# A change to a kernel

A Trainium2 kernel in raw Bass. Each change is traced through the code before it is run; then its result is given, and at the end why.

## The inputs

From the reference program:

~~~python
D_MODEL = 2048
BATCH = 1
SEQ = 256
DEPTH = 1
GRID_W = 64
CTX_LEN = 256
Q_BLOCK = 128
HEAD_DIM = 128
BRANCH_W = 512
N_BRANCHES = 4
MIX_W = N_BRANCHES * BRANCH_W
A_HEADS = 4
A_KV_HEADS = 2
B_HEADS = 4
NA_KH = 8
NA_KW = 16
C_HEADS = 4
C_KV_HEADS = 2
WINDOW = 128
D_HEADS = 4
MLA_KV_RANK = 512
MLA_NOPE = 128
MLA_ROPE = 64
MLA_V = 128
MLA_QK = MLA_NOPE + MLA_ROPE
ROPE_THETA = 10000.0
EPS = 1e-6
IN_SPLITS = (
    A_HEADS * HEAD_DIM, A_KV_HEADS * HEAD_DIM, A_KV_HEADS * HEAD_DIM, BRANCH_W,
    B_HEADS * HEAD_DIM, B_HEADS * HEAD_DIM, B_HEADS * HEAD_DIM, BRANCH_W,
    C_HEADS * HEAD_DIM, C_KV_HEADS * HEAD_DIM, C_KV_HEADS * HEAD_DIM, BRANCH_W,
    D_HEADS * MLA_QK, MLA_KV_RANK, MLA_ROPE, BRANCH_W,
)
IN_COLS = sum(IN_SPLITS)
PLE_DIM = 256
SSM_HEAD_DIM = 64
SSM_INNER = D_MODEL
SSM_HEADS = SSM_INNER // SSM_HEAD_DIM
SSM_GROUPS = 4
SSM_STATE = 128
SSM_CONV = 4
SSM_CHUNK = 128
SSM_HPG = SSM_HEADS // SSM_GROUPS
ATT_HEAD_DIM = 64
FFN_CONV = 3
def setup_inputs(seed=0):
    out = dict(first_inputs(seed))
    for name, value in second_inputs(seed + 1).items():
        if name != "x":
            out[name + "_2"] = value
    return out
def setup_inputs(seed=0):
    import zlib
    import numpy as np
    out = dict(_drawn_inputs(seed))
    spreads = {}
    factors = {'ctx': 3.539,
     'norm_g': 8.0,
     'b_ada': 8.0,
     'a_q_g': 8.0,
     'a_k_g': 8.0,
     'b_q_g': 8.0,
     'b_k_g': 8.0,
     'b_rpb': 8.0,
     'c_q_g': 8.0,
     'c_k_g': 8.0,
     'c_sink': 8.0,
     'd_q_g': 8.0,
     'd_k_g': 8.0,
     'd_kv_g': 8.0,
     'd_w_uk': 6.962,
     'attn_norm_g_2': 3.142,
     'conv_b_2': 28.072,
     'd_skip_2': 200.0,
     'ssm_norm_g_2': 37.776,
     'q_norm_g_2': 67.683,
     'k_norm_g_2': 8.0,
     'sinks_2': 200.0,
     'ffn_norm_g_2': 13.317,
     'ffn_conv_b_2': 13.267,
     'ple_norm_g_2': 200.0,
     'ple_post_g_2': 200.0}
    for name, (base, spread) in spreads.items():
        noise = np.random.default_rng([zlib.crc32(name.encode()), seed]).standard_normal(out[name].shape)
        drawn = base * np.exp(spread * noise) if base else spread * noise
        out[name] = __import__('jax').numpy.asarray(drawn.astype(out[name].dtype))
    for name, factor in factors.items():
        out[name] = (out[name] * factor).astype(out[name].dtype)
    return out
~~~

## The kernel

This version passes the check below. Parts that the changes do not touch are left out, as marked.

~~~python
from contextlib import ExitStack
import numpy as np
import concourse.bass as bass
from concourse import mybir
F32 = mybir.dt.float32
FR = mybir.dt.float32r
I32 = mybir.dt.int32
ALU = mybir.AluOpType
ACT = mybir.ActivationFunctionType
AX = mybir.AxisListType.X
P = 128
D = 2048
NT = 2
KD = D // P
EPS = 1e-6
NEG = -1e30
# ... lines 17 to 21 left out
W = 512
# ... lines 23 to 28 left out
PCW = 2624
JOBS2 = ([(5152, 512, "T"), (5120, 32, "N")] + [(c, 512, "T") for c in range(5664, 8224, 512)]
# ... lines 31 to 37 stand in the diff
    c[:, K_ID:K_ID + P] = np.eye(P)
    c[0::32, K_SEL] = 1.0
    c[1::32, K_SEL + 1] = 1.0
    up = i[None, :] <= i[:, None]
    c[:, K_CMASK:K_CMASK + P] = np.where(up, 0, NEG)
    c[:, K_CMASK + P:K_CMASK + 2 * P] = np.where(up.T, 0, NEG)
    qc, kc = (i % 64)[:, None], np.arange(64)[None, :]
    cs = np.clip(qc - 8, 0, 48)
    c[:, K_BMASK:K_BMASK + 64] = np.where((kc >= cs) & (kc < cs + 16), 0, NEG)
    for off, n in ((K_ROPEH, 64), (K_ROPER, 32)):
        f = n // 2
        inv = (np.float32(10000.0) ** (-np.arange(f, dtype=np.float32) / np.float32(f))).astype(np.float32)
        for t in range(NT):
            tok = t * P + i
            ang = np.concatenate([(tok // 64).astype(np.float32)[:, None] * inv,
                                  (tok % 64).astype(np.float32)[:, None] * inv], axis=1)
            c[:, off + 2 * n * t:off + 2 * n * t + n] = np.cos(ang)
            c[:, off + 2 * n * t + n:off + 2 * n * (t + 1)] = np.sin(ang)
# ... lines 56 to 62 stand in the diff
class Chain:
    def __init__(self, eng, sem):
        self.eng, self.sem, self.n, self.extra = eng, sem, 0, None
# ... lines 66 to 75 left out
def bcast(ap, *dims):
    return ap.to_broadcast([P, *dims])
def build(nc, a, out):
    ctx = ExitStack()
    with ctx:
        BASE = 16512
        def at(name, off, shape, dt=F32):
            return nc.alloc_sbuf_tensor_at(name, list(shape), dt, offset=BASE + 4 * off)
        def sem(name):
            return ctx.enter_context(nc.semaphore(name))
        raw = at("raw", 0, [P, RING, 1024])
        whi = at("whi", 4096, [P, RING, 1024], FR)
        wlo = at("wlo", 8192, [P, RING, 1024], FR)
        XHL = at("xhl", 12288, [P, 2, 15360], FR)
        XH, XL = XHL[:, 0, :], XHL[:, 1, :]
        TMP = at("tmp", 51032, [P, 2, 512])
        ID = at("ident", 52056, [P, P])
        COLS = at("cols", 52184, [P, 256])
        SEL = at("sel", 52440, [P, 2])
        ST = at("st", 52576, [P, 632])
# ... lines 96 to 98 left out
        ADA = [at(f"ada_ring{i}", o, [P, 1024]) for i, o in enumerate(
            (24576, 25600, 26624, 37888, 38912, 39936, 40960, 41984, 49984, 48448, 47104))]
        GW = [at(f"gate_w{i}", o, [P, 1024]) for i, o in enumerate((40960, 47936))]
        GACC = [at(f"gate_acc{i}", o, [P, W]) for i, o in enumerate((41984, 48960, 22528, 25152))]
        GLO = [at(f"gate_acc_low{i}", o, [P, W], FR) for i, o in enumerate((41984, 48960, 22528, 25152))]
        GHI = [at(f"gate_acc_high{i}", o, [P, W], FR) for i, o in enumerate((40960, 41472, 47936, 48448))]
        ONE32, ONE32R = at("ones_wide", 49472, [P, 32]), at("ones_wide_r", 49504, [P, 32], FR)
# ... lines 106 to 148 left out
        XST = at("xs_t", 43008, [P, NT, D])
        XDT = at("x_dt", 27648, [P, NT, D])
# ... lines 151 to 157 stand in the diff
        KC2 = at("const2", 50000, [P, 5 * P])
        FRQ = at("freq", 50640, [P, 8])
# ... lines 160 to 165 left out
        IDR = at("ident_r", 41984, [P, P], FR)
        MKR = at("swa_mask_r", 42112, [P, 256], FR)
        KDUP = [at(f"k_dup{t}", o, [P, 8, P]) for t, o in enumerate((4096, 7168))]
# ... lines 169 to 176 left out
        PXH, PXL = at("p_hi", 49152, [P, 512], FR), at("p_lo", 49664, [P, 512], FR)
        PE_ = at("pe", 37888, [P, NT, D])
        PG = at("ple_gain", 35840, [P, D])
        SG = at("sig", 23040, [P, NT, 512])
        bank = [ctx.enter_context(nc.psum_tensor(f"bank{i}", [P, 512], F32)) for i in range(8)]
# ... lines 182 to 187 stand in the diff
                                           for o in (296, 360, 456, 848 - 64, 520, 584))
        ANG, ANG_K = ST[:, 544:560], ST[:, 560:576]
# ... lines 190 to 194 left out
        DT_EA, CS, DL, NSINK = S2[:, 424:456], S2[:, 648:744], S2[:, 744:776], S2[:, 264:296]
# ... lines 196 to 238 left out
        s_dt_v, s_dt_a, s_cs = sem("dt_vector"), sem("dt_scalar"), sem("cumsum_psum")
        y_init = sem("y_init")
# ... lines 241 to 248 stand in the diff
        rb_ps, rb_ready, xb_ready = sem("root_rows_psum"), sem("root_rows"), sem("conv_input")
        s_ang, s_sin = sem("angles"), sem("sines")
# ... lines 251 to 276 left out
        N_END = N_PG + 32
        R_X, R_KV, R_O1, R_IN2, R_O2, R_PP, R_UP, R_PG = 0, 16, 20, 28, 36, 52, 53, 61
# ... lines 279 to 285 stand in the diff
            return bank[u % 2] if u < 32 else bank[(0, 1, 4, 5)[u % 4]]
        def pt_copies(u, by_dve):
            dve = sum(v <= u for v in PT_BY_DVE)
# ... lines 289 to 299 left out
        def ada_tile(n):
            part, i, g = n // 8 % 2, n // 16, n % 8
            return a["w_ada"][256 * g:256 * g + 256, part * D + i * W:part * D + (i + 1) * W]
        GATE_AT = {n: (g,) for g, n in enumerate([10, 12, 14, 16] + list(range(32, 48)) + [56, 58, 60, 62]
# ... lines 304 to 333 left out
        for n, (jj, g) in enumerate(IN1_ORDER):
# ... lines 335 to 511 left out
        def _(g):
# ... lines 513 to 559 left out
            g.dma_start(RTAB[:, :], a["const"][:, K_ROPEH:K_ROPEH + 256]).then_inc(s_tabh, 16)
# ... lines 561 to 569 left out
            for o, name in enumerate(("d_q_g", "d_k_g")):
                g.dma_start(G1D[:, 192 * o:192 * o + 192], a[name][0].partition_broadcast(P)).then_inc(s_tab, 16)
            g.dma_start(RTABD[:, :], a["const"][:, K_ROPER:K_ROPER + 128]).then_inc(s_tab, 16)
            g.dma_start(BMK[:, :], a["const"][:, K_BMASK:K_BMASK + 64]).then_inc(s_tab, 16)
            g.dma_start(SNK1[:, 0:4], a["c_sink"][0].partition_broadcast(P)).then_inc(s_tab, 16)
            g.dma_start(CM[:, :], a["const"][:, K_CMASK:K_CMASK + 256]).then_inc(s_tab, 16)
# ... lines 576 to 582 left out
            for t in range(NT):
                for r in range(2):
                    for h in range(4):
                        row = rpb_dram[0, (h * 7 + 3 - 2 * t - r) * P + 63:(h * 7 + 3 - 2 * t - r) * P + 64]
                        src = bass.AP(row.tensor, row.offset, [[4 * 7 * P - 1, 64], [P, 4], [1, 64]])
                        g.dma_start(BM[64 * r:64 * r + 64, t, h, :, :], src).then_inc(s_bm, 16)
            roots(SSQ["D"] + 8, 16, 192)
            g.wait_ge(o_done, 32)
# ... lines 591 to 596 stand in the diff
                               (128, "q_norm_g_2", 64), (192, "k_norm_g_2", 64)):
                g.dma_start(S2[:, o:o + n], a[name][0].partition_broadcast(P)).then_inc(s_t5, 16)
            g.dma_start(POS[:, :], a["positions_2"]).then_inc(s_t5, 16)
            roots_h()
            g.wait_ge(evac, J_IN2)
# ... lines 602 to 607 stand in the diff
            g.wait_ge(seg_ps, 16)
            g.dma_start(H[:, :, :], h_dram).then_inc(s_h, 16)
# ... lines 610 to 627 left out
        def _(act):
            own = Chain(act, a_own)
            def hi(n, slot, size, count):
# ... lines 631 to 633 left out
                nc.scalar.activation(whi[:, slot, 0:size], raw[:, slot, 0:size], ACT.Copy).then_inc(hi_ready, 1)
# ... lines 635 to 637 left out
            def copy(dst, src):
                return nc.scalar.activation(dst, src, ACT.Copy)
# ... lines 640 to 653 left out
            def one_round(first, k):
                r, (_, pieces, place) = first + k, ROUNDS[first][k]
                act.wait_ge(tr, r + 1)
                if pieces[0][3] is not None and r % 2 == 1:
                    if r >= 2:
                        act.wait_ge(xl_ready, r - 1)
                    for c0, c1, scale, shift in pieces:
                        ins = nc.scalar.activation(TMP[:, 1, c0:c1], round_bank(r)[:, c0:c1], ACT.Identity, scale=scale,
                                                   bias=shift)
                    own(ins)
                    copy(XH[:, place:place + 512], TMP[:, 1, :]).then_inc(xh_ready, 1)
                    return
                for c0, c1, scale, shift in pieces:
                    dst, src = (PXH if first == R_PP else XH)[:, place + c0:place + c1], round_bank(r)[:, c0:c1]
                    if scale is None:
                        ins = copy(dst, src)
                    elif shift is None:
                        ins = nc.scalar.activation(dst, src, ACT.Copy, scale=scale)
                    else:
                        ins = nc.scalar.activation(dst, src, ACT.Identity, scale=scale, bias=shift)
# ... lines 674 to 688 left out
            def groups(first, todo, b0=6):
                for k, (src, dst) in enumerate(todo, first):
# ... lines 691 to 695 left out
                    copy(dst, b).then_inc(ht_copied, 1)
# ... lines 697 to 707 left out
            def copy_pt(u, buf):
# ... lines 709 to 711 left out
                copy(buf[:, u % 2, :], bank[2 + u % 2][:, :]).then_inc(pt_copied, 1)
            act.dma_start(CROW[0:16, :], a["c"].rearrange("a (k p) -> (a k) p", p=P)).then_inc(s_rows, 16)
            act.dma_start(CROW[16:32, :], a["c_ctx"].rearrange("(k p) -> k p", p=P)).then_inc(s_rows, 16)
            act.dma_start(ID[:, :], a["const"][:, K_ID:K_ID + P]).then_inc(s_start, 16)
            act.dma_start(SEL[:, :], a["const"][:, K_SEL:K_SEL + 2]).then_inc(s_start, 16)
# ... lines 717 to 719 left out
            nc.scalar.activation(CE[0:32, :], CROW[0:32, :], ACT.Tanh, scale=0.5).then_inc(se_exp, 1)
            for k in range(4):
# ... lines 722 to 731 left out
                if k == 1:
                    act.sem_inc(s_xsq, 1)
            for n in range(N_ADA):
                if n % 8 == 7:
# ... lines 736 to 739 left out
                    copy(MOD[:, j % 4, :], bank[4][:, :]).then_inc(evac, 1)
# ... lines 741 to 768 left out
            def gate_exp(m, k):
                act.wait_ge(sums, k)
                nc.scalar.activation(SQ[:, :].rearrange("p (t n) -> p t n", t=NT),
                                     PX[:, :, GCOL[m]:GCOL[m] + 512], ACT.Tanh, scale=0.5).then_inc(se_exp, 1)
# ... lines 773 to 778 left out
            for c in range(4):
                act.wait_ge(gw_used, 32)
                copy(GHI[c][:, :], GACC[c][:, :]).then_inc(s_ghi, 1)
# ... lines 782 to 830 left out
            def out_in2(j):
# ... lines 832 to 835 left out
                if kind == "N":
                    copy(DTF[0:32, :], b[0][0:32, 0:256]).then_inc(dt_rows, 1)
                    return
                if kind == "F":
                    for i in range(4):
                        ins = copy(xbc((c - 2048) // P + i), b[i][:, 256:512].rearrange("p (a n) -> p a n", a=1))
                    ins.then_inc(low_copied, 1)
                    return
                for t in range(NT):
# ... lines 845 to 850 left out
                    ins = nc.scalar.activation(dst, b[t][:, 0:w], ACT.Copy, scale=ST[:, 40 + t:41 + t])
                ins.then_inc(evac, 1)
            def later_in2(j, back):
                c, w, kind = JOBS2[j - J_IN2]
                if w == 32 and back == 3:
                    act.wait_ge(dt_t, 1)
                    for t in range(NT):
                        ins = nc.scalar.activation(DTR[:, t, :], banks_of(j)[1][:, 32 * t:32 * t + 32], ACT.Copy,
                                                   scale=ST[:, 40 + t:41 + t])
                    ins.then_inc(evac, 1)
                if j == J_IN2 and back == 4:
                    act.wait_ge(rb_ps, 1)
                    copy(RB[:, :], bank[2][:, 0:256]).then_inc(rb_ready, 1)
                if w == 32 and back == 5:
                    act.wait_ge(s_dt_v, 1)
                    own(nc.scalar.activation(DT_E, DT_T, ACT.Exp))
                    nc.scalar.activation(DT_EA, S2[:, 32:64], ACT.Exp)
# ... lines 868 to 872 left out
                if c < 2048 and back == 3:
# ... lines 874 to 876 left out
                    nc.scalar.activation(ZE[:, :, :], Z[:, :, c:c + W], ACT.Tanh, scale=0.5).then_inc(se_exp, 1)
                if kind == "F" and back == 5:
                    q = (c - 2048) // W
                    act.wait_ge(xb_ready, q + 1)
                    if q >= 2:
                        act.wait_ge(cv_used, q - 1)
                    for i in range(4):
                        k = 4 * q + i
                        ins = nc.scalar.activation(CV[:, q % 2, i:i + 1, :], xbc(k), ACT.Identity,
                                                   scale=COLS[:, 200 + k:201 + k], bias=COLS[:, 80 + k:81 + k])
# ... lines 887 to 896 left out
            def decay(b):
                act.wait_ge(seg_ps, b + 1)
                if b >= 3:
                    act.wait_ge(y_mm, b - 2)
# ... lines 901 to 906 stand in the diff
                    nc.scalar.activation(E1, CS[:, 32:64], ACT.Exp).then_inc(s_dt_a, 1)
# ... lines 908 to 911 left out
                if i in (22, 23):
                    for k in (2 * i - 44, 2 * i - 43):
                        act.wait_ge(st_ps, k + 1)
                        copy(PREV[:, k * W:(k + 1) * W], bank[(2, 3, 6, 7)[k]][:, :]).then_inc(st_ready, 1)
# ... lines 916 to 922 left out
            def qk_copy(k):
                act.wait_ge(ht, HT_Q + k + 1)
                b = bank[4 + k % 2][:, :].rearrange("p (a c) -> p a c", a=2)
                if k < 8:
                    copy(Q_GROUPS[k][1], b).then_inc(ht_copied, 1)
                else:
                    g = k - 8
                    copy(KT2[:, 2 * g:2 * g + 2, :], b).then_inc(ht_copied, 1)
            def y_square(k):
# ... lines 932 to 935 left out
                    own(ins)
# ... lines 937 to 957 stand in the diff
                         KV2[:, t, 0:512].rearrange("p (h d) -> p h d", h=8)).then_inc(kdup_ready, 1)
# ... lines 959 to 961 left out
                if b == 11:
                    act.wait_ge(z_done, 4)
                    copy(IDR[:, :], ID[:, :])
                    copy(MKR[:, 0:256], KC2[:, 0:256]).then_inc(s_mr, 1)
# ... lines 966 to 982 left out
            def out_pp(j):
                b, c = PP_BANKS[j - J_PP], (j - J_PP) * W
                act.wait_ge(tile_used, N_PP + j - J_PP + 1)
                for t in range(NT):
                    ins = copy(PE_[:, t, c:c + W], bank[b[t]][:, :])
# ... lines 988 to 1001 left out
            def low_half(b4, used):
                act.wait_ge(tile_used, used)
                for f in range(4):
                    ins = copy(UX[:, f, :], b4[f][:, 256:512])
                ins.then_inc(low_copied, 1)
            for n in range(N_UP + 2, N_UP + 16):
# ... lines 1008 to 1012 left out
                if n == N_UP + 15:
                    act.wait_ge(g_ready, 1)
                    nc.scalar.activation(EG[:, :, :], AG[:, :, :], ACT.Tanh, scale=0.5).then_inc(e_ready, 1)
            with act.Fori(0, 10) as i:
                for k in range(16):
# ... lines 1018 to 1022 left out
                    if k == 8:
                        act.wait_ge(ff_ready, i + 1)
                        copy(XH[:, bass.ds(i * 1024 + 4096, 1024)].rearrange("p (c t) -> p c t", c=4),
# ... lines 1026 to 1028 left out
                    if k == 15:
                        act.wait_ge(g_ready, i + 2)
                        act.wait_ge(ff_lo, i + 1)
                        nc.scalar.activation(EG[:, :, :], AG[:, :, :], ACT.Tanh, scale=0.5).then_inc(e_ready, 1)
# ... lines 1033 to 1037 left out
            copy(XH[:, 14336:15360].rearrange("p (c t) -> p c t", c=4), EG[:, :, :]).then_inc(ff_hi, 1)
# ... lines 1039 to 1066 left out
            for t in range(NT):
# ... lines 1068 to 1071 left out
                nc.scalar.activation(SG[:, t, :], banks_of(J_PG + 3)[t][:, :], ACT.Tanh,
                                     scale=ST[:, 42 + t:43 + t]).then_inc(se_exp, 1)
        @block.vector
        def _(dve):
            own = Chain(dve, v_own)
            tt_, ts_, stt = nc.vector.tensor_tensor, nc.vector.tensor_scalar, nc.vector.scalar_tensor_tensor
            def lo(n, slot, size):
                dve.wait_ge(hi_ready, n + 1)
                tt_(wlo[:, slot, 0:size], raw[:, slot, 0:size], whi[:, slot, 0:size].bitcast(F32),
                    ALU.subtract).then_inc(lo_ready, 1)
# ... lines 1082 to 1102 left out
            def one_round(first, k):
# ... lines 1104 to 1111 left out
                if pieces[0][3] is not None:
                    tt_(XL[:, place:place + 512], TMP[:, r % 2, :], XH[:, place:place + 512].bitcast(F32),
                        ALU.subtract).then_inc(xl_ready, 1)
# ... lines 1115 to 1178 left out
            dve.sem_inc(s_cols, 1)
            def mod_columns(i):
# ... lines 1181 to 1188 left out
                dve.sem_inc(s_bb, 1)
# ... lines 1190 to 1204 left out
            def gate_tile(g):
# ... lines 1206 to 1213 left out
                dve.sem_inc(gw_used, 1)
            def gate_low(c):
                dve.wait_ge(s_ghi, c + 1)
                tt_(GLO[c][:, :], GACC[c][:, :], GHI[c][:, :].bitcast(F32), ALU.subtract).then_inc(s_glo, 1)
# ... lines 1218 to 1244 left out
            def negmax(u, nh, width, scale, masked, nsink):
# ... lines 1246 to 1251 left out
                if nsink is None:
                    ts_(NM[:, u % 4, 0:nh], MX[:, u % 4, 0:nh], -scale, None, ALU.mult).then_inc(nm_ready, 1)
                    return
                own(stt(NM[:, u % 4, 0:nh], MX[:, u % 4, 0:nh], -scale, nsink, ALU.mult, ALU.min))
                tt_(MX[:, u % 4, 0:nh], NM[:, u % 4, 0:nh], nsink, ALU.subtract).then_inc(nm_ready, 1)
# ... lines 1257 to 1286 left out
            def attend1(first, end, begun=False):
# ... lines 1288 to 1290 left out
                for u in range(first, end):
# ... lines 1292 to 1307 left out
                    if u in (15, 22):
                        key_rope(u // 16, 1)
                        dve.sem_inc(kd_ready, 1)
# ... lines 1311 to 1314 left out
            def later_in1(j, back):
                jj = j - J_IN1
                if jj in QKV_JOBS:
# ... lines 1318 to 1324 left out
                    if back == 5:
                        head_squares(m, 2)
                        head_squares(m, 3)
                        dve.sem_inc(sums, 1)
# ... lines 1329 to 1334 left out
                    if back == 12:
                        head_scale(m, 2)
                        head_scale(m, 3)
                        dve.sem_inc(hd_ready, 1)
                if jj == 11:
# ... lines 1340 to 1343 left out
                    if back == 6:
                        dve.sem_inc(s_dq, 1)
# ... lines 1346 to 1352 left out
                    if back == 12:
                        dve.sem_inc(hd_ready, 1)
                if jj in GATE_JOBS and back == 5:
                    gate(GATE_JOBS[jj], 2 + MIX.index(GATE_JOBS[jj]))
                if jj == 13:
# ... lines 1358 to 1361 left out
                    if back == 6:
                        dve.sem_inc(sums, 1)
                    if back == 9:
                        dve.wait_ge(rstd, 5)
                        for tt in range(4):
                            ins = ts_(LATENT[tt], LATENT[tt], ST[:, 36 + tt:37 + tt], None, ALU.mult)
# ... lines 1368 to 1383 left out
            for t in range(NT):
                v = BM[:, t].rearrange("p h r c -> p (h r) c")
                ins = stt(v, v, 1.0 / S128, over_heads(BMK[:, :], 16), ALU.mult, ALU.add)
            own(ins)
            own(ts_(SNK1[:, 4:8], SNK1[:, 0:4], -1.0, None, ALU.mult))
            def later_kv(j, back):
                if j == J_KV and back == 3:
# ... lines 1391 to 1393 left out
                    dve.sem_inc(sums, 1)
# ... lines 1395 to 1421 left out
            def normalize(src, col, parts, dst):
                for k in parts:
                    c = k * W
                    for t in range(NT):
                        ins = ts_(dst[:, t, c:c + W], src[:, t, c:c + W], ST[:, col + t:col + t + 1], None, ALU.mult)
                    ins.then_inc(xn_ready, 1)
            def dt_part(back):
                if back == 3:
                    dve.wait_ge(s_t5, 9 * 16)
                    dve.wait_ge(evac, J_IN2 + 2)
                    own(tt_(DT_V, DTR, S2[:, 0:32].rearrange("p (a h) -> p a h", a=1).to_broadcast([P, NT, 32]),
                            ALU.add))
                    own(ts_(DT_T, DT_V, -1.0, None, ALU.mult))
                    tt_(DT_T, DT_T, DT_V, ALU.min).then_inc(s_dt_v, 1)
                    own(nc.vector.tensor_copy(POSF, POS[:, :]))
                    for t in range(NT):
                        ins = ts_(ANG_[:, t, :], FRQ[:, :], POSF[:, t:t + 1], None, ALU.mult)
                    own(ins)
                if back == 4:
                    own(ts_(ANG_K, ANG, 1.0 / (2 * np.pi), None, ALU.mult))
                    own(nc.vector.tensor_copy(ANG_I, ANG_K))
                    own(nc.vector.tensor_copy(ANG_K, ANG_I))
                    for part in (6.28125, 0.0019350051879882812, 3.019915981956753e-07):
                        own(stt(ANG, ANG_K, -part, ANG, ALU.mult, ALU.add))
                if back == 5:
                    own(ts_(ANG, ANG, 3.1415925, -3.1415925, ALU.min, ALU.max))
                    own(ts_(ANG2, ANG, -1.0, None, ALU.mult))
                    own(tt_(ANG2, ANG2, ANG, ALU.min))
                    ts_(ANG2, ANG2, float(np.pi / 2), None, ALU.add).then_inc(s_ang, 1)
# ... lines 1451 to 1458 stand in the diff
                heads = [q3[t][:, 8 * k:8 * k + 8, :] if k < 4 else heads3(KV2[:, t, 0:512], 8) for t in range(NT)]
# ... lines 1460 to 1477 left out
                if back == 8:
# ... lines 1479 to 1482 left out
                    if k == 4:
                        dve.sem_inc(qk_ready, 1)
            def later_in2(j, back):
# ... lines 1486 to 1490 left out
                if c < 2048 and back == 4:
                    dve.wait_ge(se_exp, 6 + c // W)
                    own(silu_from_tanh(ZE[:, :, :], Z[:, :, c:c + W]))
                    dve.sem_inc(z_done, 1)
# ... lines 1495 to 1497 left out
                if back == 3:
# ... lines 1499 to 1503 left out
                    dve.sem_inc(evac, 1)
                if back == 4:
# ... lines 1506 to 1509 left out
                    dve.sem_inc(xb_ready, 1)
                if back in (6, 7, 8):
# ... lines 1512 to 1514 left out
                    for i in range(4):
# ... lines 1516 to 1518 left out
                        ins = stt(y[:, tap:256], x[:, 0:256 - tap], wt, y[:, tap:256], ALU.mult, ALU.add)
# ... lines 1520 to 1523 left out
                if back == 11:
                    dve.wait_ge(cve_ready, q + 1)
                    own(stt(xbc(4 * q, 4), CVE[:, q % 2], 1.0, CV[:, q % 2], ALU.add, ALU.mult))
                    dve.sem_inc(cv_used, 1)
                    if q == 5:
                        dve.sem_inc(hd_ready, 1)
            for n in range(N_IN2 + 2, N_IN2 + 5):
                split(n)
            one_round(R_IN2, 6)
            one_round(R_IN2, 7)
# ... lines 1534 to 1544 stand in the diff
                tt_(heads3(Y[:, t, :], 32), heads3(XST[:, t, :], 32), b32(S2[:, 64:96]), ALU.mult).then_inc(y_init, 1)
            def states_step(i):
                if i == 3:
# ... lines 1548 to 1553 stand in the diff
                if i == 15:
                    dve.wait_ge(ht_copied, HT_XS + 9)
                    own(x_dt(0))
                if i == 17:
                    dve.wait_ge(s_dt_a, 2)
                    tt_(heads3(XDEC[:, :], 32), heads3(XDT[:, 0, :], 32), b32(DEC), ALU.mult).then_inc(xd_ready, 1)
                if i in (18, 20):
                    t = (i - 18) // 2
# ... lines 1562 to 1572 stand in the diff
                if i in (25, 26, 28, 29):
                    k = (25, 26, 28, 29).index(i)
# ... lines 1575 to 1577 left out
                    own(tt_(heads3(YO[:, :], 8), heads3(bank[(2, 3, 6, 7)[k]][:, :], 8), b32(E1[:, 8 * k:8 * k + 8]),
                            ALU.mult))
                    own(tt_(Y[:, 1, k * W:(k + 1) * W], Y[:, 1, k * W:(k + 1) * W], YO[:, :], ALU.add))
                    dve.sem_inc(yo_done, 1)
                if i == 30:
                    x_dt(1).then_inc(xd_ready, 1)
# ... lines 1584 to 1592 left out
                tt_(yv, yv, Z[:, t, g4 * W:(g4 + 1) * W], ALU.mult).then_inc(y_out, 1)
            for b in range(16):
# ... lines 1595 to 1602 stand in the diff
                    add_y(b // 2 - 1)
            def scores2(u):
# ... lines 1605 to 1607 left out
            def output2(u):
# ... lines 1609 to 1611 left out
                tt_(q3[t][:, heads[0]:heads[-1] + 1:2, :], heads3(bank[6 + u % 2][:, 0:64 * nh], nh),
                    b32(RS[:, u % 4, 0:nh]), ALU.mult).then_inc(o_done, 1)
# ... lines 1614 to 1616 left out
            for u in range(32, 56):
# ... lines 1618 to 1625 left out
                if 38 <= u < 46:
# ... lines 1627 to 1630 left out
                    ts_(yv, yv, ST[:, 120 + k:121 + k], None, ALU.mult).then_inc(y_scaled, 1)
# ... lines 1632 to 1657 left out
            def whole(b4, count):
# ... lines 1659 to 1662 left out
                dve.sem_inc(evac, 1)
            def conv3(acc, chunk, part):
                def tap(k, i):
                    x, y = UX[:, i, :], acc[:, i, :]
                    wt = FC[:, bass.ds(chunk + ((2 - k) * 88 + i), 1)]
                    if k == 0:
                        return ts_(y, x, wt, FC[:, bass.ds(chunk + (264 + i), 1)], ALU.mult, ALU.add)
                    return stt(y[:, k:256], x[:, 0:256 - k], wt, y[:, k:256], ALU.mult, ALU.add)
                i = 2 * (part // 2)
                if part % 2 == 0:
# ... lines 1673 to 1679 left out
            def after_up(pair, part):
                if part == -1:
                    whole(UB, 6 + 2 * pair + 2)
                elif part < 4:
                    conv3(AU, pair * 4 + 44, part)
                if part == 4:
                    dve.wait_ge(e_ready, pair + 1)
                    own(stt(EG[:, :, :], EG[:, :, :], 1.0, AG[:, :, :], ALU.add, ALU.mult))
                if part == 5:
                    stt(EG[:, :, :], EG[:, :, :], 0.5, AU[:, :, :], ALU.mult, ALU.mult).then_inc(ff_ready, 1)
            def low_product(pair, place):
                dve.wait_ge(ff_hi, pair + 1)
                sl = bass.ds(place, 1024) if not isinstance(place, int) else slice(place, place + 1024)
                tt_(XL[:, sl].rearrange("p (c t) -> p c t", c=4), EG[:, :, :],
                    XH[:, sl].bitcast(F32).rearrange("p (c t) -> p c t", c=4), ALU.subtract).then_inc(ff_lo, 1)
            def after_gate(pair, part):
# ... lines 1696 to 1699 left out
                if part == 3:
                    dve.sem_inc(g_ready, 1)
# ... lines 1702 to 1747 left out
            def out_pg(j):
# ... lines 1749 to 1752 left out
                stt(H[:, :, c:c + W], SG[:, :, :], 0.5, H[:, :, c:c + W], ALU.mult, ALU.add).then_inc(evac, 1)
            phase(N_PG, N_END - 1, out_pg, begin=N_PG + 5)
            embedding(J_PG + 3)
            for t in range(NT):
# ... lines 1757 to 1759 left out
                stt(h, s, 0.5, h, ALU.mult, ALU.add).then_inc(evac, 1)
        @block.tensor
        def _(pe):
            mm = nc.tensor.matmul
# ... lines 1764 to 1913 left out
            nc.tensor.transpose(bank[4][:, 0:32], CROW[0:32, :], ID[0:32, 0:32]).then_inc(s_ct, 1)
# ... lines 1915 to 1927 left out
            for n in range(N_ADA):
# ... lines 1929 to 1938 left out
                if n == 4:
                    pe.wait_ge(s_ctx, 9 * 16)
                    nc.tensor.transpose(bank[5][:, 0:108], G1[0:108, :], ID[0:108, 0:108])
                    nc.tensor.transpose(bank[5][:, 128:256], G2[:, :], ID[:, :]).then_inc(s_colp, 1)
# ... lines 1943 to 1965 left out
            def scores1(u):
# ... lines 1967 to 1972 left out
                ins = mm(bank[u % 2][:, :], QTS[m][:, h, t * P:(t + 1) * P], key_cols(m, j), start=True,
                         stop=m != "D")
                if m == "D":
                    ins = mm(bank[u % 2][:, :], QTRD[0:64, h, t * P:(t + 1) * P], KTR[0:64, j, :], start=False,
                             stop=True)
                ins.then_inc(sc_done, 1)
            def values1(u):
# ... lines 1980 to 1983 left out
                for blk in range(4):
                    ins = mm(output_bank(u)[:, 0:P], PT[:, u % 2, blk * P:(blk + 1) * P], value1(m, h, blk),
# ... lines 1986 to 2037 left out
                token_major(kv_banks(j), 4, 2, 2 * g, 3, 512, 0, 512, n % RING, c0=1).then_inc(tile_used, 1)
# ... lines 2039 to 2054 stand in the diff
                if u >= 36:
                    pe.wait_ge(ex_done, u - 2)
                nh, w = len(heads), 256 if t else P
                for v in (u, u + 1):
                    mm(score_bank(v)[:, :].rearrange("p (h k) -> p h k", h=nh), IDR[:, :],
                       MKR[:, 256 - w:256].rearrange("p (h k) -> p h k", h=1).to_broadcast([P, nh, w]), start=True,
                       stop=False)
                for i in range(nh):
                    for v in (u, u + 1):
                        h = UNITS2[v - 32][1][i]
                        q = 64 * (h % 2)
                        ins = mm(score_bank(v)[:, i * w:(i + 1) * w], QT2[q:q + 64, h // 2, t * P:(t + 1) * P],
# ... lines 2067 to 2069 left out
            def states_step(i):
                if i == 1:
                    pe.wait_ge(s_dt_v, 2)
                    pe.wait_ge(evac, J_IN2 + 12)
# ... lines 2074 to 2079 stand in the diff
                if i == 8:
                    pe.wait_ge(cv_used, 5)
                if 4 <= i < 13:
                    groups(HT_XS + i - 4, XS_GROUPS[i - 4:i - 3])
# ... lines 2084 to 2089 stand in the diff
                                     XBB[:, 4 + g, t * P:(t + 1) * P], start=True, stop=True)
                        ins.then_inc(cb_ps, 1)
                if i in (21, 24):
                    for k in range(4):
                        if i == 21:
                            if k == 0:
                                pe.wait_ge(cb_ready, 2)
                                pe.wait_ge(ht_copied, HT_XS + 9)
                                pe.wait_ge(xd_ready, 1)
                            mm(bank[(2, 3, 6, 7)[k]][:, :], BT[:, k, :], XDEC[:, k * W:(k + 1) * W], start=True,
                               stop=True).then_inc(st_ps, 1)
                        else:
                            if k == 0:
                                pe.wait_ge(st_ready, 4)
                            mm(bank[(2, 3, 6, 7)[k]][:, :], XBB[:, 4 + k, P:2 * P], PREV[:, k * W:(k + 1) * W],
                               start=True, stop=True).then_inc(yo_ps, 1)
# ... lines 2106 to 2111 stand in the diff
            pe.wait_ge(xd_ready, 2)
            for b in range(16):
                t, h0 = b // 8, 4 * (b % 8)
                pe.wait_ge(m_ready, b + 1)
                if b % 2 == 0 and b >= 4:
                    pe.wait_ge(y_out, b // 2 - 1)
                for i in range(4):
                    c = 64 * ((h0 + i) % 8)
                    ins = mm(bank[6 + (b // 2) % 2][:, c:c + 64], m_ring(b)[:, i, :],
                             XDT[:, t, (h0 + i) * 64:(h0 + i + 1) * 64], start=True, stop=True)
                ins.then_inc(y_mm, 1)
                if b == 14:
                    pe.wait_ge(seg_e, 14)
# ... lines 2125 to 2127 left out
                if 4 <= b < 10:
                    for k in (2 * b - 8, 2 * b - 7):
# ... lines 2130 to 2136 left out
                        for i, src in enumerate((Q_GROUPS + K_GROUPS)[k][0]):
                            ins = nc.tensor.transpose(bank[4 + k % 2][:, i * P:(i + 1) * P], src, ID[:, :])
# ... lines 2139 to 2141 left out
            def values2(u):
# ... lines 2143 to 2148 left out
                for i, h in enumerate(heads):
                    for blk in range(nb):
                        c = (i * nb + blk) * P
                        v = 512 + (h // 4) * 64
                        ins = mm(bank[6 + u % 2][:, i * 64:(i + 1) * 64], PT2[:, u % 2, c:c + P],
# ... lines 2154 to 2169 left out
            for k, n in enumerate((128, 128, 96)):
                ins = nc.tensor.transpose(bank[7][:, k * P:k * P + n], FROW[0:n, k, :], ID[0:n, 0:n])
# ... lines 2172 to 2232 left out
~~~

## The check

Each version is built for the chip and then run in the instruction-level simulator with its race detector on. The run must end, and the outputs must be finite and agree with the reference within bounds. A version can fail by a data race, a semaphore race, a deadlock, NaN or inf, wrong values, a read of memory that it has not written, or a refusal by the build. The simulator fills memory that was never written with NaN and refuses most reads of bytes that still belong to an earlier tile.

## Change 1, to the kernel above

~~~diff
--- before.py
+++ after.py
@@ -31,7 +31,8 @@
          + [(c, 512, "F") for c in range(2048, 5120, 512)] + [(c, 512, "T") for c in range(0, 2048, 512)])
 K_ID, K_SEL, K_CMASK, K_BMASK, K_ROPEH, K_ROPER, K_SWA, K_TRI, K_SLT, K_ONE, K_FREQ = \
     0, 128, 258, 514, 578, 834, 962, 1218, 1346, 1474, 1602
-K_W = 1610
+K_DIAG = 1610
+K_W = K_DIAG + 4096
 def shape_constants():
     c = np.zeros((P, K_W), np.float32)
     i = np.arange(P)
@@ -56,7 +57,9 @@
     c[:, K_SWA:K_SWA + P] = np.where(~up, 0, NEG)
     c[:, K_SWA + P:K_SWA + 2 * P] = np.where(up, 0, NEG)
     c[:, K_TRI:K_TRI + P] = i[:, None] <= i[None, :]
-    c[:, K_SLT:K_SLT + P] = i[:, None] > i[None, :]
+    c[:, K_SLT:K_SLT + P] = np.where(i[:, None] <= i[None, :], 0, NEG)
+    for h in range(32):
+        c[64 + h::32, K_DIAG + P * h:K_DIAG + P * (h + 1)] = 1.0
     c[:, K_ONE:K_ONE + P] = 1.0
     c[:, K_FREQ:K_FREQ + 8] = (np.float32(500000.0) ** (-np.arange(0, 16, 2, dtype=np.float32) / np.float32(16)))
     return c
@@ -151,7 +154,10 @@
         CBT = at("cbt", 26624, [P, NT, 4, P])
         Y = at("y", 37888, [P, NT, D])
         MR = [at(f"m_ring{i}", o, [P, 4, P]) for i, o in enumerate((51032, 51544, 8192))]
-        RR = [at(f"r_ring{i}", o, [P, 4, P]) for i, o in enumerate((47104, 47616, 43008, 43520))]
+        RR = [at(f"r_ring{i}", o, [P, 4, P], FR) for i, o in enumerate((47104, 47616, 43008, 43520))]
+        ADT4, STA = at("adt_signed", 50656, [P, NT, P]), at("cumsum_stationary", 50656, [P, NT, P], FR)
+        CH, CL = at("cumsum_high", 51032, [P, NT, P], FR), at("cumsum_low", 51288, [P, NT, P], FR)
+        MSKR, IDR2 = at("decay_mask_r", 50384, [P, P], FR), at("ident_r2", 50512, [P, P], FR)
         BT = at("b_t", 48128, [P, 4, P])
         YO = at("y_off", 48640, [P, 512])
         S2 = at("small2", 49152, [P, 848])
@@ -182,6 +188,7 @@
         rpb_dram = nc.dram_tensor("rpb_rows_dram", (64, 4 * 7 * P), F32).ap()
         h_dram = nc.dram_tensor("h_dram", (P, NT, D), F32).ap()
         gate_dram = nc.dram_tensor("gate_dram", (4, W), F32).ap()
+        m_dram = nc.dram_tensor("cumsum_diag_dram", (NT, P, 4096), F32).ap()
         pe_dram = nc.dram_tensor("pe_dram", (P, NT, D), F32).ap()
         DTR = ST[:, 480:544].rearrange("p (t h) -> p t h", t=NT)
         DT_V, DT_T, DT_L, DT_E, DT, ADT = (S2[:, o:o + 64].rearrange("p (t h) -> p t h", t=NT)
@@ -241,8 +248,11 @@
         cb_ps, cb_ready = sem("cb_psum"), sem("cb_ready")
         xd_ready, st_ps, st_ready = sem("x_dt_ready"), sem("states_psum"), sem("states_ready")
         yo_ps, yo_done = sem("y_off_psum"), sem("y_off_added")
-        seg_in_a = sem("seg_in_by_scalar")
-        seg_in, seg_ps, seg_e, m_ready = sem("seg_in"), sem("seg_psum"), sem("seg_exp"), sem("m_ready")
+        seg_in = [sem(f"seg_rows_loaded{i}") for i in range(4)]
+        seg_ps, seg_e, m_ready = sem("seg_psum"), sem("seg_exp"), sem("m_ready")
+        s_adt4, s_cst, s_chi, s_clo, s_sta = (sem("adt_signed"), sem("cumsum_rows_psum"), sem("cumsum_high"),
+                                              sem("cumsum_low"), sem("cumsum_stationary"))
+        s_mz, s_md = sem("cumsum_diag_zeros"), sem("cumsum_diag_stored")
         y_mm, y_out = sem("y_products"), sem("y_added")
         cv_ready, cve_ready = sem("conv_ready"), sem("conv_tanh")
         low_copied, tap0, cv_used = sem("low_half_copied"), sem("conv_first_tap"), sem("conv_used")
@@ -279,7 +289,6 @@
         TILES, LAST = [], {}
         def banks_of(j):
             return bank[0:4] if j % 2 == 0 else bank[4:8]
-        SEG_BY_ACT = (8, 11, 14)
         def output_bank(u):
             return bank[4 + u % 2] if u < 31 else bank[0]
         def score_bank(u):
@@ -591,6 +600,8 @@
             g.wait_ge(s_gst, 64)
             g.dma_start(GATE[:, :], gate_dram.rearrange("c n -> (c n)").partition_broadcast(P)).then_inc(s_gt, 16)
             g.dma_start(H[:, :, :], a["x"][0].rearrange("(t p) n -> p t n", p=P)).then_inc(s_h, 16)
+            for t in range(NT):
+                g.dma_start(m_dram[t], a["const"][:, K_DIAG:K_DIAG + 4096]).then_inc(s_mz, 16)
             g.dma_start(KC2[:, :], a["const"][:, K_SWA:K_SWA + 5 * P]).then_inc(s_t5, 16)
             g.dma_start(FRQ[:, :], a["const"][:, K_FREQ:K_FREQ + 8]).then_inc(s_t5, 16)
             for o, name, n in ((0, "dt_bias_2", 32), (32, "a_log_2", 32), (64, "d_skip_2", 32), (96, "sinks_2", 32),
@@ -602,6 +613,22 @@
             g.dma_start(h_dram, H[:, :, :]).then_inc(s_hs, 16)
             for k in range(5):
                 roots(QK2 + 16 * k, 16, 64)
+            g.wait_ge(s_mz, 32)
+            g.wait_ge(s_clo, 1)
+            for t in range(NT):
+                for rows, part in ((0, CH), (32, CL)):
+                    corner = m_dram[t, rows:rows + 1, 0:1]
+                    diag = bass.AP(corner.tensor, corner.offset, [[4096 + P, 32], [1, P]])
+                    g.dma_start(diag, part[rows:rows + 32, t, :].bitcast(F32)).then_inc(s_md, 16)
+            g.wait_ge(s_md, 64)
+            g.wait_ge(xb_ready, 6)
+            for b in range(16):
+                if b == 2:
+                    g.wait_ge(xd_ready, 1)
+                if b >= 4:
+                    g.wait_ge(seg_ps, b - 3)
+                g.dma_start(RR[b % 4][:, :, :].rearrange("p h l -> p (h l)").bitcast(F32),
+                            m_dram[b // 8, :, W * (b % 8):W * (b % 8 + 1)]).then_inc(seg_in[b % 4], 16)
             g.wait_ge(s_hs, 16)
             g.wait_ge(y_init, 2)
             g.wait_ge(xd_ready, 2)
@@ -901,6 +928,17 @@
                 nc.scalar.activation(m_ring(b), bank[b % 4][:, :].rearrange("p (h l) -> p h l", h=4),
                                      ACT.Exp).then_inc(seg_e, 1)
             def states_step(i):
+                if i == 4:
+                    act.wait_ge(s_cst, 1)
+                    copy(CH[:, :, :], bank[3][:, 0:2 * P].rearrange("p (t l) -> p t l", t=NT)).then_inc(s_chi, 1)
+                if i == 7:
+                    act.wait_ge(s_clo, 1)
+                    for t in range(NT):
+                        copy(STA[0:64, t, :], KC2[0:64, 512:640])
+                    copy(STA[64:96, :, :], CH[64:96, :, :].bitcast(F32))
+                    copy(STA[96:128, :, :], CL[96:128, :, :].bitcast(F32))
+                    copy(MSKR[:, :], KC2[:, 384:512])
+                    copy(IDR2[:, :], ID[:, :]).then_inc(s_sta, 1)
                 if i == 5:
                     act.wait_ge(s_dt_v, 3)
                     nc.scalar.activation(DEC, DL, ACT.Exp)
@@ -937,21 +975,12 @@
                 else:
                     ins.then_inc(group_sums, 1)
             act.wait_ge(qk_ready, 1)
-            def seg_rows(b):
-                t, h0 = b // 8, 4 * (b % 8)
-                act.wait_ge(seg_ps, b - 3)
-                for i in range(4):
-                    ins = nc.scalar.activation(RR[b % 4][:, i, :], KC2[:, 256:384], ACT.Copy,
-                                               scale=ADT[:, t, h0 + i:h0 + i + 1])
-                ins.then_inc(seg_in_a, 1)
             for b in range(16):
                 if b == 0:
                     decay(2)
                     later_in2(J_O2 - 1, 3)
                 if b >= 3:
                     decay(b)
-                if b + 3 in SEG_BY_ACT:
-                    seg_rows(b + 3)
                 if 1 <= b <= 4:
                     t, i = (b - 1) // 2, (b - 1) % 2
                     copy(KDUP[t][:, :, 64 * i:64 * i + 64],
@@ -1451,8 +1480,13 @@
                 if back == 7:
                     dve.wait_ge(s_dt_a, 1)
                     own(stt(DT, DT_V, 0.0, DT_L, ALU.max, ALU.add))
-                    stt(ADT, DT, -1.0, DT_EA.rearrange("p (a h) -> p a h", a=1).to_broadcast([P, NT, 32]),
-                        ALU.mult, ALU.mult).then_inc(s_dt_v, 1)
+                    own(stt(ADT, DT, -1.0, DT_EA.rearrange("p (a h) -> p a h", a=1).to_broadcast([P, NT, 32]),
+                            ALU.mult, ALU.mult))
+                    dve.sem_inc(s_dt_v, 1)
+                    for t in range(NT):
+                        for k in range(4):
+                            ins = ts_(ADT4[:, t, 32 * k:32 * k + 32], ADT[:, t, :], 1.0 - 2.0 * (k // 2), None, ALU.mult)
+                    ins.then_inc(s_adt4, 1)
                     own(ts_(NSINK, S2[:, 96:128], -1.0, None, ALU.mult))
             q3 = [heads3(Q2[:, t, :], 32) for t in range(NT)]
             def qk_part(k, j, back):
@@ -1534,11 +1568,6 @@
             def b32(ap, n=64):
                 return ap.rearrange("p (h d) -> p h d", d=1).to_broadcast([P, ap.shape[1], n])
             tri3 = over_heads(KC2[:, 256:384], 4)
-            def seg_rows(b):
-                t, h0 = b // 8, 4 * (b % 8)
-                if b >= 4:
-                    dve.wait_ge(seg_ps, b - 3)
-                tt_(RR[b % 4][:, :, :], tri3, b32(ADT[:, t, h0:h0 + 4], P), ALU.mult).then_inc(seg_in, 1)
             def x_dt(t):
                 return tt_(heads3(XDT[:, t, :], 32), heads3(XST[:, t, :], 32), b32(DT[:, t, :]), ALU.mult)
             def skip(t):
@@ -1548,6 +1577,10 @@
                     dve.wait_ge(s_cs, 1)
                     own(nc.vector.tensor_copy(CS, bank[2][:, 0:96]))
                     tt_(DL, CS[:, 64:96], CS[:, 0:32], ALU.subtract).then_inc(s_dt_v, 1)
+                if i == 5:
+                    dve.wait_ge(s_chi, 1)
+                    tt_(CL[:, :, :], bank[3][:, 0:2 * P].rearrange("p (t l) -> p t l", t=NT),
+                        CH[:, :, :].bitcast(F32), ALU.subtract).then_inc(s_clo, 1)
                 if i == 13:
                     dve.wait_ge(ht_copied, HT_XS + 4)
                     skip(0)
@@ -1562,11 +1595,6 @@
                     dve.wait_ge(cb_ps, t + 1)
                     tt_(CBT[:, t], bank[3 - t][:, :].rearrange("p (g l) -> p g l", g=4), tri3,
                         ALU.mult).then_inc(cb_ready, 1)
-                if i == 21:
-                    seg_rows(0)
-                    seg_rows(1)
-                if i in (23, 24):
-                    seg_rows(i - 21)
                 if i == 22:
                     dve.wait_ge(st_ps, 4)
                     skip(1)
@@ -1595,8 +1623,6 @@
                 t, g4 = b // 8, (b % 8) // 2
                 dve.wait_ge(seg_e, b + 1)
                 tt_(m_ring(b), m_ring(b), over_heads(CBT[:, t, g4, :], 4), ALU.mult).then_inc(m_ready, 1)
-                if b + 4 < 16 and b + 4 not in SEG_BY_ACT:
-                    seg_rows(b + 4)
                 if b == 3:
                     later_in2(J_O2 - 1, 4)
                 if b % 2 == 0 and b:
@@ -2039,16 +2065,14 @@
             attend1(8, 32, True)
             pe.wait_ge(o_done, 31)
             jobs(N_O1, J_O1, O1_T, 256, moving=R_O1)
-            TRI, SLT, ONE = KC2[:, 256:384], KC2[:, 384:512], KC2[:, 512:640]
+            TRI, ONE = KC2[:, 256:384], KC2[:, 512:640]
             def seg(b):
-                by_act = sum(a <= b for a in SEG_BY_ACT)
-                if b in SEG_BY_ACT:
-                    pe.wait_ge(seg_in_a, by_act)
-                else:
-                    pe.wait_ge(seg_in, b + 1 - by_act)
+                pe.wait_ge(seg_in[b % 4], 16 * (b // 4 + 1))
                 if b >= 4:
                     pe.wait_ge(seg_e, b - 3)
-                mm(bank[b % 4][:, :], SLT, RR[b % 4][:, :, :].rearrange("p h l -> p (h l)"), start=True,
+                mm(bank[b % 4][:, :].rearrange("p (h l) -> p h l", h=4), IDR2[:, :],
+                   MSKR[:, :].rearrange("p (h l) -> p h l", h=1).to_broadcast([P, 4, P]), start=True, stop=False)
+                mm(bank[b % 4][:, :], STA[:, b // 8, :], RR[b % 4][:, :, :].rearrange("p h l -> p (h l)"), start=False,
                    stop=True).then_inc(seg_ps, 1)
             def scores2(u):
                 t, heads = UNITS2[u - 32]
@@ -2074,6 +2098,10 @@
                     for t in range(NT):
                         mm(bank[2][:, 32 * t:32 * t + 32], TRI, ADT[:, t, :], start=True, stop=True)
                     mm(bank[2][:, 64:96], ONE, ADT[:, 0, :], start=True, stop=True).then_inc(s_cs, 1)
+                    pe.wait_ge(s_adt4, 1)
+                    for t in range(NT):
+                        ins = mm(bank[3][:, P * t:P + P * t], ADT4[:, t, :], TRI, start=True, stop=True)
+                    ins.then_inc(s_cst, 1)
                 if i == 4:
                     pe.wait_ge(evac, J_IN2 + 13)
                     pe.wait_ge(cv_used, 4)
@@ -2084,6 +2112,7 @@
                 if i == 13:
                     pe.wait_ge(hd_ready, 5)
                     pe.wait_ge(s_dt_v, 3)
+                    pe.wait_ge(s_clo, 1)
                     for t in range(NT):
                         for g in range(4):
                             ins = mm(bank[3 - t][:, g * P:(g + 1) * P], XBB[:, g, t * P:(t + 1) * P],
@@ -2106,6 +2135,7 @@
                 if i == 31:
                     pe.wait_ge(yo_done, 4)
                     pe.wait_ge(evac, J_O2 - 1)
+                    pe.wait_ge(s_sta, 1)
                     for b in range(4):
                         seg(b)
             jobs(N_IN2, J_IN2, IN2_T, 256, 4096, kinds=[j[2] for j in JOBS2])
~~~

### Trace

1. The diff in order, without judgement.
   - `K_DIAG`/`K_W` widen the constants. The SLT block becomes a 0/NEG mask, and 4096 diagonal columns are added.
   - `RR` becomes FR. New tiles are `ADT4`/`STA` (50656), `CH` (51032), `CL` (51288), `MSKR` (50384) and `IDR2` (50512).
   - `m_dram` is new. `seg_in` becomes four semaphores, and `s_adt4, s_cst, s_chi, s_clo, s_sta, s_mz, s_md` are new. `SEG_BY_ACT` and `seg_in_a` go.
   - GpSimd fills `m_dram`, scatters `CH`/`CL` onto its diagonal, and loads `RR` 16 times.
   - ScalarE gains steps 4 and 7 and loses `seg_rows`.
   - VectorE gains `ADT4` and step 5 and loses `seg_rows`.
   - TensorE gains a bank 3 product and waits on `s_clo` and `s_sta`. `seg` becomes two matmuls.

2. Constants and algebra. `ADT4[:, t, 32k+h]` is ADT times `1.0 - 2.0 * (k // 2)`, so rows 0-63 carry plus and rows 64-127 minus. The product with TRI puts +cs_h[l] in rows h and 32+h, and -cs_h[l] in rows 64+h and 96+h. The diagonal AP has row step 4096+128: h=0 goes to column 0, h=1 to row 1 column 128, h=31 to row 31 columns 3968-4095. `CL` starts at row 32 in the same way. `c[64 + h::32, ...]` sets rows 64+h and 96+h to one. STA holds ones in rows 0-63, CH in 64-95 and CL in 96-127. For head h, output [m,l] is CH_l + CL_l - cs_m(high) - cs_m(low) = cs_l - cs_m. The identity product adds 0 for m<=l and -1e30 otherwise, whose exponential is 0. For m<=l that is the old segment sum. Both high and low parts are kept, so the cancellation costs little.

3. ADT4 ordering. `own(stt(ADT...))` completes before `dve.sem_inc(s_dt_v, 1)`, so that sequencer increment does not run ahead. The eight writes follow, and the last carries `s_adt4`. Engine FIFO covers the first seven. PE waits `s_dt_v` 2, then `s_adt4` 1. Both come from back 7 of the dt job, before the states steps, so no cycle appears.

4. Does bank 3 still belong to another job? Step 1 on PE waits `evac` J_IN2+12 before it takes bank 2. The previous F job filled all four banks of one parity, and step 4 waits one more evacuation before groups use banks 6 and 7, so J_IN2+12 lies in banks 4-7. Bank 3 is released with bank 2. The next T jobs take only `b[0]` and `b[1]`. The two products write columns 0-127 and 128-255, each complete alone with start and stop, so clearing bits cannot harm a partial sum. ScalarE reads after `s_cst`, VectorE after `s_chi`, and PE rewrites bank 3 at step 13 after `s_clo`. No two engines touch it at once.

5. CH/CL bytes: 51032 to 51288 to 51544, exactly MR[0] and the front of TMP. DVE's `s_adt4` follows or is gated with the stream of earlier TMP reads by VectorE, though the interleaving lines are partly left out. Can `decay(0)` overwrite CH before the scatter has read it? Decay waits `seg_ps` 1, seg(0) waits `seg_in[0]` 16, and that DMA is issued after `g.wait_ge(s_md, 64)`. Four scatters of 16 make 64, so all reads have landed.

6. STA shares bytes with ADT4. ScalarE waits `s_clo`, which follows `s_chi` and `s_cst`, so PE has finished with ADT4. Rows 64-95 read CH, ScalarE's own write of step 4, observed back through VectorE's semaphore. Rows 96-127 read CL after `s_clo`. Start partitions 0, 64 and 96 are quadrant starts.

7. MSKR and IDR2 lie over KC2[384:512] and KC2[512:640]. The SLT and ONE readers: PE's ONE product precedes `s_cst`; the two STA copies read ONE before `copy(IDR2...)` in ScalarE's strict FIFO; both old `seg_rows` are gone, and ScalarE's read 256:384 anyway. MSKR's copy is element on element. `MKR` uses 0:256 and `tri3` 256:384, both untouched. KC2 has arrived: VectorE waited 9*16 on `s_t5` before the chain (KC2, FRQ, six loads into `S2`, POS make nine).

8. DRAM. The two fills give `s_mz` 32, waited before the scatters. Each RR load starts after 64 on `s_md`. The Trainium skill's DMA page says only a completion semaphore orders dependent DMAs; these waits take full counts. The fill covers all 128 rows and 4096 columns, so no byte is unwritten.

9. RR loads, first, middle and last. b=0: `seg_in[0]` 16, PE waits 16*(0+1). b=4: waits `seg_ps` 1, so seg(0) has read RR[0]; the count becomes 32, which seg(4) wants. b=15: waits `seg_ps` 12, seg(11) done; `seg_in[3]` 64, seg(15) wants 64. Only one load per semaphore is in flight, and the next cannot start before PE passed the previous wait. No semaphore race.

10. RR addresses. RR[2], RR[3] take 43008 to 44032, inside XST[:, 0, 0:1024]. Readers are `skip(0)` at 13 and `own(x_dt(0))` at 15; `xd_ready` 1 comes at 17, and g waits for it at b==2. RR[0], RR[1] take 47104 to 48128, past XST's end 47104 and up to BT 48128. They are now written after `xb_ready` 6 instead of at step 21. That count is the last F job's. Which conv buffer lives there is left out, so nothing printed shows a conflict.

11. Does g stall the others? It needs five roots, `s_clo`, `xb_ready` 6, `xd_ready` 1, then `seg_ps`. seg(0..3) need only loads 0-3, the first loads need no `seg_ps`, and `seg_ps` 1 frees load 4. VectorE no longer waits for `seg_ps`. The following waits `y_init` 2, `xd_ready` 2 and `seg_ps` 16 preceded the H load before too. ScalarE step 7 waits on VectorE step 5, which waits on ScalarE step 4: no cycle.

12. Operands. `seg` broadcasts [P,4,P] with step 0, 512 columns, one bank; the group opens with start=True and closes with stop=True, both FR on both sides. The DMA destination is bitcast to F32, so it does not cast, and it comes from GpSimd in any case. Its bytes are rounded CH/CL, zeros and ones, exact in FR. Whether the builder objects to an FR operand filled by DMA the Trainium skill does not say.

13. Weighing. Nothing followed to a failure. The riskiest access is the early load of RR[0]/RR[1], and behind it the CH bytes shared with MR[0]. The second closes with `g.wait_ge(s_md, 64)`; the first rests on `g.wait_ge(xb_ready, 6)`. The forecast is a pass, with some doubt left for unseen owners of 47104 and 50656.

Verdict before the run: it passes the check (chance of passing: 79 in 100).

### Result

The version failed with a data race.

~~~text
RaceCondition: Single-core race (core 0)
WRITE(ident_r2_147) without proper synchronization with prior op READ(const2_151) which is Activation instruction #596, but this WRITE is only synchronized with Activation instructions through #589.
Prior Instruction I-3106 : ACT Activation out=[dt.float32r@cumsum_stationary_143_set+128:[[256, 64], [1, 128]]] in=[dt.float32@const2_151_set+512:[[640, 64], [1, 128]], 0, 1, 0] func=ActivationFunctionType.Copy 
Current Instruction I-3110 : ACT Activation out=[dt.float32r@ident_r2_147_set:[[128, 128], [1, 128]]] in=[dt.float32@ident_54_set:[[128, 128], [1, 128]], 0, 1, 0] func=ActivationFunctionType.Copy  update:S[cumsum_stationary]++1
~~~

## Trying a fix

The message pairs two ScalarE instructions. The prior one, #596 (I-3106), is the second `copy(STA[0:64, t, :], KC2[0:64, 512:640])`; the current one, I-3110, is `copy(IDR2[:, :], ID[:, :])`, ordered only after ScalarE work through #589. `IDR2` starts at 50512, which is 50000 + 512, so it overwrites the ones that both `STA` copies read. The new `IDR2` line, placed over `KC2`, set this off: queue order starts the copies in turn but proves no finished read. A repair can supply a completion wait between those reads and the `IDR2` write. Chaining the `MSKR` copy does so in one line, since it comes after all four `STA` copies; `MSKR` overwrites only the columns that it reads itself.

~~~diff
--- before.py
+++ after.py
@@ -938,5 +938,5 @@
                     copy(STA[64:96, :, :], CH[64:96, :, :].bitcast(F32))
                     copy(STA[96:128, :, :], CL[96:128, :, :].bitcast(F32))
-                    copy(MSKR[:, :], KC2[:, 384:512])
+                    own(copy(MSKR[:, :], KC2[:, 384:512]))
                     copy(IDR2[:, :], ID[:, :]).then_inc(s_sta, 1)
                 if i == 5:
~~~

ScalarE now waits for the `MSKR` copy, and with it for every earlier `STA` copy, before `IDR2` is written. The chain is ScalarE's own, so no cycle arises, and `s_sta` still follows the last write. `CH` and `CL` stay guarded through `s_sta` and `s_md`. The remaining risk is a fault hidden until now, chiefly an earlier owner of 47104 to 48128 under the `RR` loads or of the bytes at 50656, whose lines are left out. Chance of passing: 77 in 100.

The patched version passed the check.

The pass confirms that the wait orders both `ONE` reads before the `IDR2` write, and no hidden second fault appeared; the patched version was not run on a chip. The patch cures the fault and keeps the whole change. The body of `Chain` is among the left-out lines, so that `own` adds this wait is inferred from its use and borne out by the pass. It gives up any overlap of `IDR2` with the `CH`, `CL` and `MSKR` copies. A wait on the second `ONE` read would be narrower. The forecast's earlier owners of 47104 and 50656 were guesses at left-out lines.

## Why change 1 failed

The deciding rule comes from the message: for the race detector, queue order on ScalarE does not order a write after a read; a wait or an explicit drain must show that the read completed. `act.wait_ge(s_clo, 1)` comes before the reads, so it orders only older work. Before the change, no printed ScalarE line wrote over `KC2[:, 512:640]`, so no such wait was needed.

A chip would likely be unharmed (not run): the Trainium skill's PSUM and ScalarE pages give strict FIFO with about 93 ns overlap of back-to-back ACTIVATEs, and three other copies separate the pair. Its Vector page shows that same-engine order does not protect a read after a write.

The trace in hindsight. Step 7 is wrong. It found the overlap and both readers, then closed with "the two STA copies read ONE before `copy(IDR2...)` in ScalarE's strict FIFO". It took queue order on one engine for synchronization. The printed code hints otherwise: in ScalarE's `one_round`, `own(ins)` stands before the dependent `copy(XH[:, place:place + 512], TMP[:, 1, :])`, and many VectorE steps are wrapped in `own(...)`. The useful question was which semaphore ScalarE had last observed before the `IDR2` write. It is `s_clo`, which cannot cover reads issued after it.

Step 6 handled its own case correctly: the `CH` write of step 4 comes back through `s_chi` and `s_clo`. The same test was not applied to the `ONE` reads. Step 13 then named the `RR` loads and the `CH` bytes as riskiest and left the `IDR2` overlap out; the patched version passed with both of those unchanged. The counts of steps 7 and 9 (`s_t5` nine transfers, `seg_in` 16 to 64) hold.

To carry over. When an engine writes a new tile over bytes that the same engine has read, compute both address ranges and look for a wait or an explicit drain, between the last read and the overwrite, that shows that read complete, directly or through later work; the race detector does not accept FIFO order for a write after a read.
